# A change to a kernel

A Trainium2 kernel in Tile. Each change is traced through the code before it is run; then its result is given, and at the end why.

## The inputs

From the reference program:

~~~python
D_MODEL = 1024
BATCH = 1
SEQ = 512
DEPTH = 2
N_META = 16
EPS = 1e-6
A_HEADS = 4
A_WIDTH = D_MODEL
A_HEAD_DIM = A_WIDTH // A_HEADS
A_CHUNK = 64
B_WIDTH = D_MODEL
B_BLOCKS = 8
B_BLOCK_DIM = B_WIDTH // B_BLOCKS
B_CONV = 4
LRU_C = 8.0
C_HEADS = D_MODEL // 128
C_QK_DIM = D_MODEL // (2 * C_HEADS)
C_V_DIM = 2 * C_QK_DIM
ROT_DIM = C_QK_DIM // 4
ROPE_THETA = 500000.0
Q_BLOCK = 128
D_FF = 4 * D_MODEL
N_AB = (DEPTH + 1) // 2
N_C = DEPTH // 2
AB_SPLITS = [A_WIDTH, A_WIDTH, A_WIDTH, A_WIDTH, A_HEADS, A_HEADS, B_WIDTH, B_WIDTH]
AB_IN = sum(AB_SPLITS)
C_SPLITS = [C_HEADS * 2 * C_QK_DIM, C_HEADS * 2 * C_QK_DIM, C_HEADS * C_V_DIM]
C_IN = sum(C_SPLITS)
kernel_name = "hybrid_mlstm_rglru_diffattn_trunk"
~~~

The reference program's inputs, by name, type and shape:

~~~text
x: float32 [1, 512, 1024]
meta_tokens: float32 [16, 1024]
norm_mix: float32 [2, 1024]
norm_mlp: float32 [2, 1024]
norm_final: float32 [1024]
ab_w_in: float32 [1, 1024, 6152]
ab_if_bias: float32 [1, 8]
mlstm_norm: float32 [1, 1024]
lru_conv_w: float32 [1, 4, 1024]
lru_conv_b: float32 [1, 1024]
lru_w_r: float32 [1, 8, 128, 128]
lru_b_r: float32 [1, 1024]
lru_w_i: float32 [1, 8, 128, 128]
lru_b_i: float32 [1, 1024]
lru_lambda: float32 [1, 1024]
ab_w_out: float32 [1, 2048, 1024]
c_w_in: float32 [1, 1024, 3072]
c_lambda: float32 [1, 4, 64]
c_subln: float32 [1, 128]
c_w_out: float32 [1, 1024, 1024]
mlp_w1: float32 [2, 1024, 4096]
mlp_w2: float32 [2, 4096, 1024]
~~~

## The kernel

This version passes the check below. Parts that the changes do not touch are left out, as marked.

~~~python
import functools
import math
from contextlib import ExitStack
import numpy as np
import concourse.bass as bass
from concourse import mybir
from concourse.masks import make_identity
F32 = mybir.dt.float32
F32R = mybir.dt.float32r
AF = mybir.ActivationFunctionType
ALU = mybir.AluOpType
AX = mybir.AxisListType
P = 128
T = 528
NM = 16
NR = 512
HV = 264
KB = 8
EPS = 1e-6
LAM_INIT = 0.8 - 0.6 * math.exp(-0.3)
SB = [(0, 128), (128, 128), (256, 96), (352, 96), (448, 80)]
COFF = [0, 528, 928, 1200, 1376]
CTOT = 1456
KBLK = [(0, 72), (72, 72), (144, 128), (272, 128), (400, 128)]
NEG = -(2.0 ** 100)
OUT_K = (range(0, 6), range(6, 8))
SLOTS = ("s0 t2'", "s1 v'", "t3'", "s2 t0", "s3 t1", "o' f'")
O_PUMP = 4
GATE_AT = (0, 1, 4)
FILL = ((0, 1), (2, 3), (4,), (5, 6, 7))
U_HEAD = 0
U_GATE = 24
U_O = 25
U_LRU = 33
U_OUT0 = 49
U_MLP0 = 65
U_QKV = 129
U_OUT1 = 153
U_MLP1 = 161
N_UNIT = 225
HEAD_SEQ = (list(range(U_HEAD, U_HEAD + 6)) + [U_GATE] + [U_O + i for i in range(8)]
            + list(range(U_HEAD + 6, U_HEAD + 24)))
N_S = 31
BOOST = 400
C_NMIX0, C_NMIX1, C_NMLP0, C_NMLP1, C_NFIN, C_MN, C_CW, C_CB, C_BR, C_BI, C_LAM, C_SUB, C_IB, C_FB = (
    0, 8, 16, 24, 32, 40, 48, 80, 88, 96, 104, 112, 113, 114)
N_PK = 116
def trunk(tc, hT, wu, wri, pk, lv, rope, out, probe=None):
    nc = tc.nc
    ctx = ExitStack()
    def dump(name, ap):
        if probe and name in probe:
            nc.sync.dma_start(out=probe[name], in_=ap)
    with ctx:
        cp = ctx.enter_context(tc.tile_pool(name="cp", bufs=1))
        wr = ctx.enter_context(tc.tile_pool(name="wr", bufs=2))
        wp = ctx.enter_context(tc.tile_pool(name="wp", bufs=3))
        big = ctx.enter_context(tc.tile_pool(name="big", bufs=1))
        mmp = ctx.enter_context(tc.tile_pool(name="mmp", bufs=4, space=bass.MemoryType.PSUM))
        axp = ctx.enter_context(tc.tile_pool(name="axp", bufs=4, space=bass.MemoryType.PSUM))
        dr = ctx.enter_context(tc.tile_pool(name="dr", bufs=1, space=bass.MemoryType.DRAM))
        def mmt(name):
            return mmp.tile([P, 512], F32, tag="mm", name=name)
        def axt(name):
            return axp.tile([P, 512], F32, tag="ax", name=name)
        def sc(name, dt=F32, w=T):
            return big.tile([P, T], dt, tag="s", name=name, bufs=N_S)
        def xt(name):
            hi = big.tile([P, T], F32R, tag="x", name=name + "h", bufs=32)
            lo = big.tile([P, T], F32R, tag="x", name=name + "l", bufs=32)
            return hi, lo
        def sub(eng, o, a, b):
            eng.tensor_tensor(out=o, in0=a, in1=b, op=ALU.subtract)
        def split(hl, src, sl=slice(0, T), eng=None):
            nc.scalar.copy(hl[0][:, sl], src)
            sub(eng or nc.vector, hl[1][:, sl], src, hl[0][:, sl].bitcast(F32))
        pkt = cp.tile([P, N_PK], F32, name="pkt")
        nc.sync.dma_start(out=pkt, in_=pk)
        ones = cp.tile([P, P], F32, name="ones")
        nc.vector.memset(ones, 1.0)
        epsc = cp.tile([P, 1], F32, name="epsc")
        nc.vector.memset(epsc, EPS)
        def pc(c, n=1, rows=P):
            return pkt[:rows, c:c + n]
        def soon():
            return tc.high_priority(offset=BOOST)
        seq = list(range(N_UNIT)) + list(range(N_UNIT - 8, N_UNIT))
        ready = []
        lru_seq = []
        for pr in range(4):
            lru_seq += [U_LRU + 4 * pr + i for i in range(4)] + [U_OUT0 + i for i in FILL[pr]]
        seq[U_LRU:U_OUT0 + 8] = lru_seq
        seq[0:U_LRU] = HEAD_SEQ
        state = {"next": 0, "use": 0}
        def emit_load():
            i = state["next"]
            u = seq[i]
            raw = wr.tile([P, 1024], F32, tag="raw", name=f"raw{i}")
            nc.sync.dma_start(out=raw, in_=wu[u])
            wh = wp.tile([P, 1024], F32R, tag="wh", name=f"wh{i}")
            wl = wp.tile([P, 1024], F32R, tag="wl", name=f"wl{i}")
            with soon():
                nc.scalar.copy(wh, raw)
                sub(nc.gpsimd if U_QKV + 2 <= u < U_OUT1 + 2 else nc.vector, wl, raw, wh.bitcast(F32))
            ready.append((wh, wl))
            state["next"] += 1
        def get_w(u):
            while state["next"] <= min(state["use"] + 2, len(seq) - 1):
                emit_load()
            assert seq[state["use"]] == u
            state["use"] += 1
            return ready.pop(0)
        def unit_mm(u, x, lo=0, n=T, mid=None):
            wh, wl = get_w(u)
            cuts = [(lo, n)] if n <= 512 else [(0, HV), (HV, HV)]
            ps = [mmt(f"mm{u}") for _ in cuts]
            for k in range(KB):
                if k == KB // 2 and mid:
                    mid()
                c = slice(k * P, (k + 1) * P)
                for (w, xx, first, last) in ((wh, x[k][0], True, False), (wh, x[k][1], False, False),
                                             (wl, x[k][0], False, True)):
                    for p, (s, m) in zip(ps, cuts):
                        nc.tensor.matmul(p[:, :m], w[:, c], xx[:, s:s + m],
                                         start=(k == 0 and first), stop=(k == KB - 1 and last))
            return [(p[:, :m], slice(s, s + m)) for p, (s, m) in zip(ps, cuts)]
        queue = []
        def pump(n):
            for _ in range(min(n, len(queue))):
                queue.pop(0)()
        def rsq_of(dst, v, fn, le=False, after=None):
            y = fn("rqy")
            if le:
                if le == 2:
                    with tc.issue_after(after.ins):
                        pl = nc.scalar.preload_act_table_set("natural_log_exp_and_others")
                    with tc.issue_after(pl.ins):
                        nc.scalar.activation(out=y, in_=v, func=AF.Ln)
                else:
                    nc.scalar.activation(out=y, in_=v, func=AF.Ln)
                nc.scalar.activation(out=y, in_=y, func=AF.Exp, scale=-0.5)
            else:
                nc.scalar.activation(out=y, in_=v, func=AF.Abs_reciprocal_sqrt)
            a = fn("rqa")
            nc.scalar.activation(out=a, in_=y, func=AF.Square)
            nc.vector.scalar_tensor_tensor(out=a, in0=a, scalar=-0.5, in1=v, op0=ALU.mult, op1=ALU.mult)
            dst = y if dst is None else dst
            nc.vector.scalar_tensor_tensor(out=dst, in0=a, scalar=1.5, in1=y, op0=ALU.add, op1=ALU.mult)
            return dst
        def norm_x(h, gc, lo, tag, late=False):
            x = [xt(f"{tag}x{k}") for k in range(KB)]
            fin = []
            for k in range(KB):
                hk = h[:, k, lo:]
                fin_x = nc.scalar.activation(out=x[k][0][:, lo:], in_=hk, func=AF.Copy, scale=pc(gc + k))
                nc.vector.scalar_tensor_tensor(out=x[k][1][:, lo:], in0=hk, scalar=pc(gc + k),
                                               in1=x[k][0][:, lo:].bitcast(F32), op0=ALU.mult, op1=ALU.subtract)
                if not late:
                    norm_sq(h, lo, k, fin)
            return (x, fin_x) if late else (x, fin)
        def norm_sq(h, lo, k, fin):
            sq = sc("nsq")
            nc.scalar.activation(out=sq[:, lo:], in_=h[:, k, lo:], func=AF.Square)
            if 0 < k < KB - 1:
                nc.gpsimd.tensor_tensor(out=fin[0][:, lo:], in0=fin[0][:, lo:], in1=sq[:, lo:], op=ALU.add)
            else:
                fin.append(sq)
        def norm_r(terms, lo, tag, le=False):
            w = (T - lo) // 2
            ps = [axt("nps") for _ in range(2)]
            for i, t in enumerate(terms):
                for b in range(2):
                    nc.tensor.matmul(ps[b][:, :w], ones, t[:, lo + b * w:lo + (b + 1) * w],
                                     start=(i == 0), stop=(i == 1))
            v = sc("nv")
            for b in range(2):
                idn = nc.scalar.activation(out=v[:, lo + b * w:lo + (b + 1) * w], in_=ps[b][:, :w], func=AF.Identity,
                                     bias=epsc, scale=1.0 / 1024)
            rstd = big.tile([P, T], F32, tag="rstd", name=tag + "rstd", bufs=2)
            rsq_of(rstd[:, lo:], v[:, lo:], lambda nm: sc(nm)[:, lo:], le=le, after=idn)
            return rstd, v
        def norm_in(h, gc, lo, tag, le=False):
            x, terms = norm_x(h, gc, lo, tag)
            return x, *norm_r(terms, lo, tag, le)
        def log1p_half(y, fn):
            d = fn("ld")
            nc.vector.tensor_scalar(out=d, in0=y, scalar1=2.0, scalar2=None, op0=ALU.add)
            z = fn("lz")
            nc.vector.reciprocal(out=z, in_=d)
            nc.vector.tensor_tensor(out=z, in0=y, in1=z, op=ALU.mult)
            nc.vector.tensor_tensor(out=d, in0=z, in1=z, op=ALU.mult)
            q = fn("lq")
            nc.vector.tensor_scalar(out=q, in0=d, scalar1=1.0 / 17, scalar2=None, op0=ALU.mult)
            for c in (15, 13, 11, 9, 7, 5, 3):
                nc.vector.scalar_tensor_tensor(out=q, in0=q, scalar=1.0 / c, in1=d, op0=ALU.add, op1=ALU.mult)
            nc.vector.scalar_tensor_tensor(out=q, in0=q, scalar=1.0, in1=z, op0=ALU.add, op1=ALU.mult)
            return q
        h0 = big.tile([P, KB, T], F32, tag="h", name="h0")
        emit_load()
        for k in range(KB):
            nc.sync.dma_start(out=h0[:, k, :], in_=hT[:, k, :])
        ident = cp.tile([P, P], F32, name="ident")
        make_identity(nc, ident)
        onesr = cp.tile([P, P], F32R, name="onesr")
        nc.vector.tensor_copy(out=onesr, in_=ones)
        sq0 = []
        x, last_x = norm_x(h0, C_NMIX0, 0, "a", late=True)
        rsT = cp.tile([P, 5], F32, name="rsT")
        ksc = cp.tile([P, 5], F32, name="ksc")
        aT = cp.tile([P, 5, 4], F32, name="aT")
        crow = dr.tile([4, CTOT + T], F32, name="crow")
        so = big.tile([P, KB, T], F32, tag="h", name="so")
        ya = big.tile([P, KB, T], F32, tag="y", name="ya")
        halves = [(0, 256), (256, 272)]
        rstd = v0 = None
        CROW = [(0, 0), (1, 0), (2, 0), (2, 272), (1, 400)]
        def head(hd):
# ... lines 218 to 220 left out
            for w in range(2):
                for b in range(2):
                    hl_ = xt(f"qk{w}{b}")
                    ps = unit_mm(base + w * 2 + b, x)
                    with soon():
                        for p, t_ in ps:
                            nc.scalar.copy(hl_[0][:, t_], p)
                            sub(nc.vector, hl_[1][:, t_], p, hl_[0][:, t_].bitcast(F32))
                    qk.append(hl_)
                    if hd:
                        pump(2)
                    elif w == 0 and b == 0:
                        with tc.issue_after(last_x.ins):
                            for k in range(KB):
                                norm_sq(h0, 0, k, sq0)
                    elif w == 0 and b == 1:
                        rstd, v0 = norm_r(sq0, 0, "a")
            vr = []
            for b in range(2):
                ps = unit_mm(base + 4 + b, x)
                t = sc("vr")
                with soon():
                    for p, t_ in ps:
                        nc.scalar.copy(t[:, t_], p)
                vr.append(t)
                if hd:
                    pump(2)
            queue.extend(head_steps(hd, qk, vr))
        def head_steps(hd, qk, vr):
            st = {}
            def begin():
                st["cb"] = [sc(f"cb{i}") for i in range(3)]
                st["er"] = sc("erb")
                for J, (s0, sz) in enumerate(SB):
                    n = T - s0
                    nc.sync.dma_start(out=cb(J, P), in_=crow[hd:hd + 1, COFF[J]:COFF[J] + n].partition_broadcast(P))
                    dg = cb(J, sz)[:, :sz]
                    nc.gpsimd.affine_select(out=dg, in_=dg, pattern=[[1, sz]], compare_op=ALU.is_ge, fill=-1.0e30,
                                            base=0, channel_multiplier=-1)
                nc.sync.dma_start(out=st["er"], in_=crow[hd:hd + 1, CTOT:].partition_broadcast(P))
                st["v"] = [[sc(f"v{p}{i}", F32R) for i in range(3)] for p in "hl"]
            def cb(J, sz):
                i, o = CROW[J]
                return st["cb"][i][:sz, o:o + T - SB[J][0]]
            def vv(p, J, sz, b):
                o = (J % 2) * 256 + b * P
                return st["v"][p][J // 2][:sz, o:o + P]
            def vstep(J):
                s0, sz = SB[J]
                pv = axt("pv")
                o = (J % 2) * 256
                for b in range(2):
                    nc.tensor.transpose(pv[:sz, b * P:(b + 1) * P], vr[b][:, s0:s0 + sz], ident)
                th, tl = st["v"][0][J // 2][:sz, o:o + 256], st["v"][1][J // 2][:sz, o:o + 256]
                nc.scalar.activation(out=th, in_=pv[:sz, :256], func=AF.Copy, scale=rsT[:sz, J:J + 1])
                nc.vector.scalar_tensor_tensor(out=tl, in0=pv[:sz, :256], scalar=rsT[:sz, J:J + 1],
                                               in1=th.bitcast(F32), op0=ALU.mult, op1=ALU.subtract)
            def sd(p, J, sz):
                i, o = CROW[J]
                return st["sd"][p][i][:sz, o:o + T - SB[J][0]]
            def sstep(J):
                s0, sz = SB[J]
                if J == 0:
                    st["sd"] = [[sc(f"sd{p}{i}", F32R) for i in range(3)] for p in "hl"]
                n = T - s0
                dt_ = cb(J, sz)
                nc.scalar.activation(out=dt_, in_=dt_, func=AF.Exp, bias=aT[:sz, J, hd:hd + 1])
                for (t0, m) in ([(0, HV), (HV, HV)] if n == T else [(0, n)]):
                    pss = axt("pss")
                    for b in range(2):
                        for i, (kk, qq) in enumerate(((0, 0), (0, 1), (1, 0))):
                            nc.tensor.matmul(pss[:sz, :m], qk[2 + b][kk][:, s0:s0 + sz],
                                             qk[b][qq][:, s0 + t0:s0 + t0 + m],
                                             start=(b == 0 and i == 0), stop=(b == 1 and i == 2))
                    nc.vector.scalar_tensor_tensor(out=dt_[:, t0:t0 + m], in0=pss[:sz, :m], scalar=ksc[:sz, J:J + 1],
                                                   in1=dt_[:, t0:t0 + m], op0=ALU.mult, op1=ALU.mult)
                nc.scalar.copy(sd(0, J, sz), dt_)
                sub(nc.vector, sd(1, J, sz), dt_, sd(0, J, sz).bitcast(F32))
            def acc_mm(ps, t0, tn, terms):
                todo = [(J, s0, sz) for J, (s0, sz) in enumerate(SB) if s0 < t0 + tn]
                cnt = len(todo) * len(terms)
                i = 0
                for (J, s0, sz) in todo:
                    a = max(s0, t0)
                    for (lw, p) in terms:
                        nc.tensor.matmul(ps[:, a - t0:tn], lw(J, sz), sd(p, J, sz)[:, a - s0:t0 + tn - s0],
                                         start=(i == 0), stop=(i == cnt - 1))
                        i += 1
            def nstep(b):
                if b == 0:
                    st["ns"] = [sc(f"ns{i}") for i in range(2)]
                ns = st["ns"][b]
                for (t0, tn) in halves:
                    pnum = axt("pnum")
                    acc_mm(pnum, t0, tn, [(lambda J, sz: vv(0, J, sz, b), 0), (lambda J, sz: vv(0, J, sz, b), 1),
                                          (lambda J, sz: vv(1, J, sz, b), 0)])
                    nc.vector.tensor_tensor(out=ns[:, t0:t0 + tn], in0=pnum[:, :tn],
                                            in1=so[:, hd * 2 + b, t0:t0 + tn], op=ALU.mult)
            def dstep():
                dn = st["dn"] = sc("dn")
                for (t0, tn) in halves:
                    pden = axt("pden")
                    acc_mm(pden, t0, tn, [(lambda J, sz: onesr[:sz, :], 0), (lambda J, sz: onesr[:sz, :], 1)])
                    nc.scalar.activation(out=dn[:, t0:t0 + tn], in_=pden[:, :tn], func=AF.Square, scale=math.sqrt(EPS))
                nc.vector.tensor_tensor(out=dn, in0=dn, in1=st["er"], op=ALU.max)
                sq = st["sq"] = [sc(f"sq{b}") for b in range(2)]
                for b in range(2):
                    nc.scalar.activation(out=sq[b], in_=st["ns"][b], func=AF.Square)
                nc.gpsimd.tensor_tensor(out=sq[0], in0=sq[0], in1=sq[1], op=ALU.add)
            def fstep():
                dn, sq = st["dn"], st["sq"]
                for b in range(2):
                    pq = axt("pssq")
                    c = slice(b * HV, (b + 1) * HV)
                    nc.tensor.matmul(pq[:, :HV], ones, sq[0][:, c], start=True, stop=True)
                    nc.vector.scalar_tensor_tensor(out=dn[:, c], in0=pq[:, :HV], scalar=1.0 / 256, in1=dn[:, c],
                                                   op0=ALU.mult, op1=ALU.add)
                rs = rsq_of(None, dn, sc)
                for b in range(2):
                    nc.vector.scalar_tensor_tensor(out=ya[:, hd * 2 + b, :], in0=st["ns"][b],
                                                   scalar=pc(C_MN + hd * 2 + b), in1=rs, op0=ALU.mult, op1=ALU.mult)
# ... lines 342 to 352 left out
        for J, (s0, sz) in enumerate(SB):
            nc.tensor.matmul(psr[:sz, J:J + 1], rstd[0:1, s0:s0 + sz], ident[0:1, 0:1], start=True, stop=True)
        for J, (s0, sz) in enumerate(SB):
# ... lines 356 to 362 left out
        def gate_a():
# ... lines 364 to 366 left out
            fT = cp.tile([P, 20], F32, name="fT")
            lT = cp.tile([P, 20], F32, name="lT")
# ... lines 369 to 373 left out
            hl = log1p_half(lT, lambda nm: cp.tile([P, 20], F32, name=nm + "g"))
# ... lines 375 to 404 left out
        def gate_c():
            psa = axt("psa")
            for J, (s0, sz) in enumerate(SB):
                nc.tensor.matmul(psa[:sz, J * 4:J * 4 + 4], gt["ar"][:, s0:s0 + sz], ident[0:4, 0:4],
                                 start=True, stop=True)
            for J, (s0, sz) in enumerate(SB):
                nc.vector.tensor_copy(out=aT[:sz, J, :], in_=psa[:sz, J * 4:J * 4 + 4])
# ... lines 412 to 424 left out
        sp = cp.tile([P, 8], F32, name="sp")
        spn = cp.tile([P, 8], F32, name="spn")
        ta = cp.tile([P, 8], F32, name="ta")
        nc.scalar.activation(out=ta, in_=pc(C_LAM, 8), func=AF.Abs)
        nc.scalar.activation(out=ta, in_=ta, func=AF.Exp, scale=-1.0)
        hl2 = log1p_half(ta, lambda nm: cp.tile([P, 8], F32, name=nm))
        nc.vector.tensor_scalar(out=ta, in0=pc(C_LAM, 8), scalar1=-1.0, scalar2=0.0, op0=ALU.mult, op1=ALU.max)
        nc.vector.scalar_tensor_tensor(out=ta, in0=hl2, scalar=2.0, in1=ta, op0=ALU.mult, op1=ALU.add)
        nc.vector.tensor_scalar(out=sp, in0=ta, scalar1=-8.0, scalar2=None, op0=ALU.mult)
        nc.vector.tensor_scalar(out=spn, in0=ta, scalar1=8.0, scalar2=None, op0=ALU.mult)
        GC0 = math.sqrt(2.0 / math.pi)
        lru = {}
        def conv_in(b):
            i, pr = b % 2, b // 2
            if i == 0:
                rawg = wr.tile([P, 512], F32, tag="rawg", name="rawg", bufs=1)
                nc.sync.dma_start(out=rawg, in_=wri[pr])
                gw = sc("gh", F32R), sc("gl", F32R)
                split(gw, rawg, slice(0, 512))
                lru["gw"] = gw
            xb = sc("xb")
            ps = unit_mm(U_LRU + 4 * pr + i, x)
            with soon():
                for p, t in ps:
                    nc.vector.tensor_tensor(out=xb[:, t], in0=p, in1=rstd[:, t], op=ALU.mult)
            xc = sc("xc")
            nc.vector.tensor_scalar(out=xc, in0=xb, scalar1=pc(C_CW + 24 + b), scalar2=pc(C_CB + b),
                                    op0=ALU.mult, op1=ALU.add)
            for j in (2, 1, 0):
                d = 3 - j
                nc.vector.scalar_tensor_tensor(out=xc[:, d:], in0=xb[:, :T - d], scalar=pc(C_CW + 8 * j + b),
                                               in1=xc[:, d:], op0=ALU.mult, op1=ALU.add)
            sp_ = sc("xch", F32R), sc("xcl", F32R)
            split(sp_, xc)
            lru[b] = {"xc": xc, "sp": sp_, "gw": lru["gw"]}
        def gate_unit(b):
            i, pr = b % 2, b // 2
            ps2 = unit_mm(U_LRU + 4 * pr + 2 + i, x)
            g, t = sc("g"), sc("gt")
            with soon():
                for p, t_ in ps2:
                    nc.vector.tensor_tensor(out=g[:, t_], in0=p, in1=rstd[:, t_], op=ALU.mult)
            nc.scalar.activation(out=t, in_=g, func=AF.Square)
            nc.gpsimd.tensor_scalar(out=t, in0=t, scalar1=GC0 * 0.044715, scalar2=GC0, op0=ALU.mult, op1=ALU.add)
            nc.gpsimd.tensor_tensor(out=t, in0=t, in1=g, op=ALU.mult)
            nc.scalar.activation(out=t, in_=t, func=AF.Tanh)
            nc.vector.scalar_tensor_tensor(out=g, in0=t, scalar=1.0, in1=g, op0=ALU.add, op1=ALU.mult)
            lru[b]["g"] = g
        def gates(b):
# ... lines 474 to 478 left out
            for w in range(2):
                c = slice((2 * w + i) * P, (2 * w + i + 1) * P)
                o = sc(f"ri{w}")
                for a in range(2):
                    pg = axt("pg")
                    tk = slice(a * HV, (a + 1) * HV)
                    for t, (ww, xx) in enumerate(((gh, xch), (gh, xcl), (gl, xch))):
                        nc.tensor.matmul(pg[:, :HV], ww[:, c], xx[:, tk], start=(t == 0), stop=(t == 2))
                    lru["sig"] = nc.scalar.activation(out=o[:, tk], in_=pg[:, :HV], func=AF.Sigmoid,
                                                      bias=pc((C_BR, C_BI)[w] + b))
                d["ri"].append(o)
            nc.gpsimd.tensor_tensor(out=d["ri"][1], in0=d["ri"][1], in1=d["xc"], op=ALU.mult)
        def recur(pr):
            pair = [(2 * pr + i, lru.pop(2 * pr + i)) for i in range(2)]
            with tc.issue_after(lru["sig"].ins):
                for b, d in pair:
                    r = d["ri"][0]
                    d["a"], d["a2"] = sc("a_"), sc("a2")
                    nc.scalar.activation(out=d["a"], in_=r, func=AF.Exp, scale=sp[:, b:b + 1])
                    last = nc.scalar.activation(out=r, in_=r, func=AF.Tanh, scale=spn[:, b:b + 1])
                    nc.scalar.activation(out=d["a2"], in_=d["a"], func=AF.Square)
                    nc.vector.scalar_tensor_tensor(out=d["a2"], in0=d["a2"], scalar=1.0, in1=r, op0=ALU.add, op1=ALU.mult)
            for b, d in pair:
                with tc.issue_after(last.ins):
                    nc.scalar.activation(out=d["a2"], in_=d["a2"], func=AF.Sqrt)
                u = d["ri"][1]
                nc.vector.tensor_tensor(out=u, in0=u, in1=d["a2"], op=ALU.mult)
                hh = d["xc"]
                nc.vector.tensor_tensor_scan(out=hh, data0=d["a"], data1=u, initial=0.0, op0=ALU.mult, op1=ALU.add)
                nc.vector.scalar_tensor_tensor(out=yb[:, b, :], in0=d["g"], scalar=0.5, in1=hh, op0=ALU.mult, op1=ALU.mult)
        for pr in range(4):
            b = 2 * pr
            conv_in(b)
            pump(2)
# ... lines 513 to 516 left out
            if pr == 0:
# ... lines 518 to 521 left out
                h = big.tile([P, KB, T], F32, tag="h", name="h")
                for k in range(KB):
                    nc.sync.dma_start(out=h[:, k, :], in_=hT[:, k, :])
                def add_out(u, c, xx):
                    ps = unit_mm(u, xx)
                    with soon():
                        for p, t in ps:
                            nc.vector.tensor_tensor(out=h[:, c, t], in0=p, in1=h[:, c, t], op=ALU.add)
                yb = big.tile([P, KB, T], F32, tag="y", name="yb")
            gates(b)
            gate_unit(b + 1)
            add_out(U_OUT0 + FILL[pr][0], FILL[pr][0], yas)
            gates(b + 1)
            if pr == 3:
                recur(pr)
            for c in FILL[pr][1:]:
                add_out(U_OUT0 + c, c, yas)
            if pr < 3:
                recur(pr)
        dump("yb", yb)
        ybs = [xt(f"yb{k}") for k in range(KB)]
# ... lines 543 to 546 left out
        dump("h1", h)
        def mlp(u0, gc, lo, tag, last=None):
            n = T - lo
            mx, terms = norm_x(h, gc, lo, tag)
            for q in range(4):
                a = []
                for j in range(KB):
                    ps = unit_mm(u0 + q * 16 + j, mx, lo, n)
                    if q == j == 0:
                        rs, _ = norm_r(terms, lo, tag)
                    t = sc("rt")
                    for p, tk in ps:
                        nc.vector.scalar_tensor_tensor(out=t[:, tk], in0=p, scalar=0.0, in1=rs[:, tk],
                                                       op0=ALU.max, op1=ALU.mult)
                    nc.scalar.activation(out=t[:, lo:], in_=t[:, lo:], func=AF.Square)
                    a.append(xt(f"a{j}"))
                    split(a[j], t[:, lo:], slice(lo, T))
                if q == 3 and last:
                    for part in range(2):
                        s = NM + part * 256
                        for c in range(KB):
                            ps = unit_mm(u0 + q * 16 + 8 + c, a, s, 256)
                            nc.vector.tensor_tensor(out=h[:, c, s:s + 256], in0=ps[0][0], in1=h[:, c, s:s + 256],
                                                    op=ALU.add)
                            last(part, c, s)
                else:
                    for c in range(KB):
                        ps = unit_mm(u0 + q * 16 + 8 + c, a, lo, n)
                        for p, tk in ps:
                            nc.vector.tensor_tensor(out=h[:, c, tk], in0=p, in1=h[:, c, tk], op=ALU.add)
        mlp(U_MLP0, C_NMLP0, 0, "m")
        dump("h2", h)
        x, rstd, _ = norm_in(h, C_NMIX1, 0, "d", le=2)
# ... lines 580 to 583 left out
        lvt = cp.tile([1, 4, 64], F32, name="lvt")
        nc.sync.dma_start(out=lvt, in_=lv)
        lp = cp.tile([1, 2, 64], F32, name="lp")
        for i in range(2):
            nc.vector.tensor_tensor(out=lp[:, i, :], in0=lvt[:, 2 * i, :], in1=lvt[:, 2 * i + 1, :], op=ALU.mult)
        ls = cp.tile([1, 2], F32, name="ls")
        nc.vector.tensor_reduce(out=ls, in_=lp, axis=AX.X, op=ALU.add)
        nc.scalar.activation(out=ls, in_=ls, func=AF.Exp)
        lm = cp.tile([1, 1], F32, name="lm")
        sub(nc.vector, lm, ls[:, 0:1], ls[:, 1:2])
        nc.vector.tensor_scalar(out=lm, in0=lm, scalar1=LAM_INIT, scalar2=None, op0=ALU.add)
        psl = axt("psl")
        nc.tensor.matmul(psl[:, 0:1], ones[0:1, :], lm, start=True, stop=True)
        lam = cp.tile([P, 1], F32, name="lam")
        nc.vector.tensor_copy(out=lam, in_=psl[:, 0:1])
        mkf = cp.tile([P, P], F32, name="mkf")
# ... lines 600 to 602 left out
        mkr = cp.tile([P, P], F32R, name="mkr")
        nc.vector.tensor_copy(out=mkr, in_=mkf)
        idr = cp.tile([P, P], F32R, name="idr")
        nc.vector.tensor_copy(out=idr, in_=ident)
        gsub = cp.tile([P, 1], F32, name="gsub")
        nc.vector.tensor_scalar(out=gsub, in0=pc(C_SUB), scalar1=1.0 - LAM_INIT, scalar2=None, op0=ALU.mult)
        shuf = [i for i in range(32)]
        for i in range(8):
# ... lines 611 to 613 left out
        def slot(hd, i):
            for s in SLOTS[i].split():
                g = hd - 1 - s.count("'")
                if 0 <= g < 8:
                    steps[g][s.rstrip("'")]()
        def attend(hd):
            u = U_QKV + hd * 3
            rot = []
            for w in range(2):
                lo = NM if w == 0 else 0
                n = T - lo
                ps = unit_mm(u + w, x, lo, n, mid=lambda: slot(hd, 1 + 2 * w))
                raw, sh = sc("qr"), sc("qs")
                with soon():
                    for p, tk in ps:
                        nc.scalar.copy(raw[:, tk], p)
                nc.vector.stream_shuffle(out=sh[:, lo:], in_=raw[:, lo:], mask=shuf)
                nc.gpsimd.tensor_tensor(out=raw[:, lo:], in0=raw[:, lo:], in1=tb[0][:, lo:], op=ALU.mult)
                nc.vector.tensor_tensor(out=sh[:, lo:], in0=sh[:, lo:], in1=tb[1][:, lo:], op=ALU.mult)
                nc.vector.tensor_tensor(out=raw[:, lo:], in0=raw[:, lo:], in1=sh[:, lo:], op=ALU.add)
                hl_ = (sc("rh", F32R), sc("rl", F32R))
                split(hl_, raw[:, lo:], slice(lo, T))
                rot.append(hl_)
                slot(hd, 2 + 2 * w)
            vr = sc("vr1")
            steps.append(attn_steps(hd, rot, vr))
            ps = unit_mm(u + 2, x, mid=lambda: slot(hd, 5))
            with soon():
                for p, tk in ps:
                    nc.vector.tensor_tensor(out=vr[:, tk], in0=p, in1=rstd[:, tk], op=ALU.mult)
            slot(hd + 1, 0)
        def attn_steps(hd, rot, vr):
            (qH, qL), (kH, kL) = rot
            st = {}
            def vstep():
                st["v"] = vt = [[sc(f"v1{p}{i}", F32R) for i in range(2)] for p in "hl"]
                pvs = [axt("pv1"), axt("pv1")]
                for j, (s0, sz) in enumerate(KBLK):
                    c = slice((j % 4) * P, (j % 4 + 1) * P)
                    nc.tensor.transpose(pvs[j // 4][:sz, c], vr[:, s0:s0 + sz], ident)
                for (i, sz, c) in ((0, 72, slice(0, 256)), (0, P, slice(256, 512)), (1, P, slice(0, P))):
                    nc.scalar.copy(vt[0][i][:sz, c], pvs[i][:sz, c])
                    sub(nc.vector, vt[1][i][:sz, c], pvs[i][:sz, c], vt[0][i][:sz, c].bitcast(F32))
            def sstep(I):
                nk = NM + P * (I + 1)
                es = []
                ss = cp.tile([P, 4], F32, tag="ss", name="ss", bufs=4)
                mx = cp.tile([P, 4], F32, tag="mx", name="mx", bufs=4)
                for c in range(2):
                    pr = slice(64 * c, 64 * c + 64)
                    qs = slice(NM + I * P, NM + (I + 1) * P)
                    cuts = [(0, HV), (HV, HV)] if nk == T else [(0, nk)]
                    spans = [(axt("psc"), s0, m) for (s0, m) in cuts]
                    nb = cp.tile([P, 1], F32, tag=f"nb{c}", name=f"nb{c}", bufs=4)
                    e = sc(f"e{c}")
                    for r, (d, s0, m) in enumerate(spans):
                        for i, (a, b) in enumerate(((qH, kH), (qH, kL), (qL, kH))):
                            nc.tensor.matmul(d[:, :m], a[pr, qs], b[pr, s0:s0 + m], start=(i == 0),
                                             stop=(i == 2 and s0 + m != nk))
                        if s0 + m == nk:
                            nc.tensor.matmul(d[:, m - P:m], idr, mkr, start=False, stop=True)
                        nc.vector.tensor_reduce(out=mx[:, 2 * c + r:2 * c + r + 1], in_=d[:, :m], axis=AX.X, op=ALU.max)
                    if len(spans) == 2:
                        nc.vector.tensor_tensor(out=mx[:, 2 * c:2 * c + 1], in0=mx[:, 2 * c:2 * c + 1],
                                                in1=mx[:, 2 * c + 1:2 * c + 2], op=ALU.max)
                    nc.vector.tensor_scalar(out=nb, in0=mx[:, 2 * c:2 * c + 1], scalar1=-0.125, scalar2=None,
                                            op0=ALU.mult)
                    for r, (d, s0, m) in enumerate(spans):
                        nc.scalar.activation(out=e[:, s0:s0 + m], in_=d[:, :m], func=AF.Exp, bias=nb,
                                             scale=0.125, accum_out=ss[:, c + 2 * r:c + 2 * r + 1])
                    es.append(e)
                rs2 = cp.tile([P, 2], F32, tag="rs2", name="rs2", bufs=4)
                if nk == T:
                    nc.vector.tensor_tensor(out=ss[:, 0:2], in0=ss[:, 0:2], in1=ss[:, 2:4], op=ALU.add)
                nc.vector.reciprocal(out=rs2, in_=ss[:, 0:2])
                nc.vector.tensor_tensor(out=rs2[:, 1:2], in0=rs2[:, 1:2], in1=lam, op=ALU.mult)
                nc.vector.tensor_scalar(out=es[1][:, :nk], in0=es[1][:, :nk], scalar1=rs2[:, 1:2], scalar2=None,
                                        op0=ALU.mult)
                nc.vector.scalar_tensor_tensor(out=es[0][:, :nk], in0=es[0][:, :nk], scalar=rs2[:, 0:1],
                                               in1=es[1][:, :nk], op0=ALU.mult, op1=ALU.subtract)
                st[I] = es[0]
            def tstep(I):
                if I == 0:
                    st["pp"] = big.tile([P, 2, 1792], F32R, tag="y", name="pp")
                pp = st["pp"]
                pts = [axt("pt")] + ([axt("pt")] if I == 3 else [])
                for j in range(I + 2):
                    s0, sz = KBLK[j]
                    nc.tensor.transpose(pts[j // 4][:sz, (j % 4) * P:(j % 4 + 1) * P], st[I][:, s0:s0 + sz], ident)
                evs = [(pts[0][:72, :256].rearrange("p (a b) -> p a b", a=2),
                        lambda p: pp[:72, p, :1024].rearrange("p (a b) -> p a b", a=2)[:, :, I * P:(I + 1) * P])]
                if I == 1:
                    evs.append((pts[0][:, 256:384], lambda p: pp[:, p, 1024:1152]))
                if I >= 2:
                    evs.append((pts[0][:, 256:512].rearrange("p (a b) -> p a b", a=2),
                                lambda p: pp[:, p, 1024:1792].rearrange("p (a b) -> p a b", a=2)[:, :, (I - 1) * P:I * P]))
                if I == 3:
                    evs.append((pts[1][:, :P], lambda p: pp[:, p, 1408:1536]))
                for (src, dst) in evs:
                    nc.scalar.copy(dst(0), src)
                    sub(nc.vector, dst(1), src, dst(0).bitcast(F32))
            def ostep():
                pp, vt = st["pp"], st["v"]
                po = st["po"] = axt("po")
                i = 0
                for j, (s0, sz) in enumerate(KBLK):
                    q0 = max(0, j - 1) * P
                    o = (0, 512, 1024, 1536, 1408)[j]
                    c = slice((j % 4) * P, (j % 4 + 1) * P)
                    for (a, b) in ((0, 0), (0, 1), (1, 0)):
                        nc.tensor.matmul(po[:, q0:], vt[a][j // 4][:sz, c], pp[:sz, b, o:o + NR - q0],
                                         start=(i == 0), stop=(i == 14))
                        i += 1
                sq = st["sq"] = sc("osq")
                nc.scalar.activation(out=sq[:, :NR], in_=po, func=AF.Square)
            def fstep():
                po, sq = st["po"], st["sq"]
                pq = axt("poq")
                nc.tensor.matmul(pq, ones, sq[:, :NR], start=True, stop=True)
                v = sq
                nc.scalar.activation(out=v[:, :NR], in_=pq, func=AF.Identity, bias=epsc, scale=1.0 / P)
                ors = rsq_of(None, v[:, :NR], lambda nm: sc(nm)[:, :NR], le=True)
                nc.vector.scalar_tensor_tensor(out=ors, in0=po, scalar=gsub, in1=ors, op0=ALU.mult, op1=ALU.mult)
                split(co[hd], ors, slice(NM, T))
            f = functools.partial
            return {"s0": f(sstep, 0), "s1": f(sstep, 1), "s2": f(sstep, 2), "s3": f(sstep, 3), "t0": f(tstep, 0),
                    "t1": f(tstep, 1), "t2": f(tstep, 2), "t3": f(tstep, 3), "v": vstep, "o": ostep, "f": fstep}
        for hd in range(8):
            attend(hd)
        for i in range(1, 6):
            slot(8, i)
        for part, ks in enumerate(OUT_K):
            w = None
            for i, (c, k) in enumerate((c, k) for c in range(KB) for k in ks):
                if i % 8 == 0:
                    w = get_w(U_OUT1 + (6 if part else 0) + i // 8)
                    if part == 0 and i // 8 < 3:
                        slot(9, 2 * (i // 8))
                        slot(9, 2 * (i // 8) + 1)
                if k == ks[0]:
                    ps = mmt("mo")
                b = slice((i % 8) * P, (i % 8 + 1) * P)
                for j, (ww, xx) in enumerate(((0, 0), (0, 1), (1, 0))):
                    nc.tensor.matmul(ps, w[ww][:, b], co[k][xx][:, NM:],
                                     start=(k == ks[0] and j == 0), stop=(k == ks[-1] and j == 2))
                if k == ks[-1]:
                    with soon():
                        nc.vector.tensor_tensor(out=h[:, c, NM:], in0=ps, in1=h[:, c, NM:], op=ALU.add)
        dump("h3", h)
        fin = {}
        def final_part(part, c, s):
            hk = h[:, c, s:s + 256]
            if c == 0:
                fin["acc"] = sc("facc")
                fin["hg"] = []
                fin["ps"] = axt("fps")
            hg = sc("hg")
            fin["hg"].append(hg)
            if c == 0:
                nc.scalar.activation(out=fin["acc"][:, :256], in_=hk, func=AF.Square)
            else:
                sq = sc("fsq")
                nc.scalar.activation(out=sq[:, :256], in_=hk, func=AF.Square)
                if c < KB - 1:
                    nc.gpsimd.tensor_tensor(out=fin["acc"][:, :256], in0=fin["acc"][:, :256], in1=sq[:, :256], op=ALU.add)
            nc.scalar.activation(out=hg[:, :256], in_=hk, func=AF.Copy, scale=pc(C_NFIN + c))
            if c < KB - 1:
                return
            ps = fin["ps"]
            nc.tensor.matmul(ps[:, :256], ones, fin["acc"][:, :256], start=True, stop=False)
            nc.tensor.matmul(ps[:, :256], ones, sq[:, :256], start=False, stop=True)
            v = sc("fv")
            nc.scalar.activation(out=v[:, :256], in_=ps[:, :256], func=AF.Identity, bias=epsc, scale=1.0 / 1024)
            frs = sc("frs")
            rsq_of(frs[:, :256], v[:, :256], lambda nm: sc(nm)[:, :256])
            for k in range(KB):
                t = fin["hg"][k]
                eng = nc.gpsimd if k in (3, 7) else nc.vector
                eng.tensor_tensor(out=t[:, :256], in0=t[:, :256], in1=frs[:, :256], op=ALU.mult)
                (nc.sync if k % 2 else nc.scalar).dma_start(out=out[k * P:(k + 1) * P, part * 256:(part + 1) * 256],
                                                           in_=t[:, :256])
        mlp(U_MLP1, C_NMLP1, NM, "n", last=final_part)
def lay_out(x, meta_tokens, norm_mix, norm_mlp, norm_final, ab_w_in, ab_if_bias, mlstm_norm, lru_conv_w, lru_conv_b,
            lru_w_r, lru_b_r, lru_w_i, lru_b_i, lru_lambda, ab_w_out, c_w_in, c_lambda, c_subln, c_w_out,
            mlp_w1, mlp_w2):
    f = np.float32
    h = np.concatenate([meta_tokens, x[0]], axis=0)
    hT = np.ascontiguousarray(h.T.reshape(KB, P, T).transpose(1, 0, 2))
    w0 = ab_w_in[0]
    wu = np.zeros((N_UNIT, P, KB, P), f)
    def put(u, m):
        wu[u, :, :, :m.shape[1]] = m.reshape(KB, P, m.shape[1]).transpose(1, 0, 2)
# ... lines 806 to 831 left out
    blocks = [(c, k) for ks in OUT_K for c in range(8) for k in ks]
    for i, (c, k) in enumerate(blocks):
        wu[U_OUT1 + i // 8, :, i % 8, :] = c_w_out[0][k * P:(k + 1) * P, c * P:(c + 1) * P]
    wri = np.stack([np.concatenate([lru_w_r[0][2 * i], lru_w_r[0][2 * i + 1], lru_w_i[0][2 * i], lru_w_i[0][2 * i + 1]],
                                   axis=1) for i in range(4)])
    pk = np.zeros((P, N_PK), f)
    def cols(c, v):
        pk[:, c:c + v.size // P] = v.reshape(-1, P).T
# ... lines 840 to 854 left out
    inv = np.power(f(500000.0), -np.arange(0, 16, 2, dtype=f) / f(16)).astype(f)
    ang = np.arange(T, dtype=f)[:, None] * inv[None, :]
    cos, sin = np.cos(ang).astype(f), np.sin(ang).astype(f)
    rope = np.zeros((2, P, T), f)
    rope[0] = 1.0
    for c in range(2):
        o = 64 * c
        rope[0, o:o + 8], rope[0, o + 8:o + 16] = cos.T, cos.T
        rope[1, o:o + 8], rope[1, o + 8:o + 16] = -sin.T, sin.T
    return {"hT": hT, "wu": wu.reshape(N_UNIT, P, 1024), "wri": wri, "pk": pk, "lv": lv, "rope": rope}
def kernel(**inputs):
    import concourse.bacc as bacc
    import concourse.tile as tile
    from concourse.bass_utils import run_bass_kernel_spmd
    arrays = lay_out(**{k: np.asarray(v) for k, v in inputs.items()})
    nc = bacc.Bacc("TRN2", target_bir_lowering=False, num_devices=1)
    arrays = {k: np.ascontiguousarray(v) for k, v in arrays.items()}
    args = [nc.dram_tensor(k, v.shape, mybir.dt.from_np(v.dtype), kind="ExternalInput").ap()
            for k, v in arrays.items()]
    args.append(nc.dram_tensor("out", (1024, NR), F32, kind="ExternalOutput").ap())
    with tile.TileContext(nc) as tc:
        trunk(tc, *args)
    r = run_bass_kernel_spmd(nc, [arrays], core_ids=[0])
    return np.ascontiguousarray(r.results[0]["out"].T).reshape(1, NR, 1024)
~~~

## The check

Each version is built for the chip and then run in the instruction-level simulator with its race detector on. The run must end, and the outputs must be finite and agree with the reference within bounds. A version can fail by a data race, a semaphore race, a deadlock, NaN or inf, wrong values, a read of memory that it has not written, or a refusal by the build. The simulator fills memory that was never written with NaN and refuses most reads of bytes that still belong to an earlier tile. Tile gives a tile its slot at its first write; tiles of one tag take their slots in the order in which the code first writes them, while other ready work may be reordered; a deadlock over slots is found when the kernel is built. The race detector takes semaphore waits and drains, with what follows from them, as order. Queue order serves between TensorE's matmuls and transposes, except in the row-tile case below; on another engine it does not order a compute instruction's write after an earlier compute instruction's read, whatever the distance. It also counts as data races, when nothing orders them, two engines on one PSUM bank and 32-partition quadrant, reads included; two matmuls from different row tiles of one tiling mode into one bank and quadrant; and two Pool instructions in which different Q7 cores both read or both write the same 16 partitions, the cores being counted from each operand's start partition. A wait on an engine's compute instruction covers its earlier compute instructions. Most reads of SBUF or PSUM bytes last written under another tensor's name are refused, padding included.

## Change 1, to the kernel above

~~~diff
--- before.py
+++ after.py
@@ -42,6 +42,7 @@
             + list(range(U_HEAD + 6, U_HEAD + 24)))
 N_S = 31
 BOOST = 400
+AX2 = 2
 C_NMIX0, C_NMIX1, C_NMLP0, C_NMLP1, C_NFIN, C_MN, C_CW, C_CB, C_BR, C_BI, C_LAM, C_SUB, C_IB, C_FB = (
     0, 8, 16, 24, 32, 40, 48, 80, 88, 96, 104, 112, 113, 114)
 N_PK = 116
@@ -63,6 +64,8 @@
             return mmp.tile([P, 512], F32, tag="mm", name=name)
         def axt(name):
             return axp.tile([P, 512], F32, tag="ax", name=name)
+        def ax2():
+            return axp.tile([P, 1024], F32, tag="ax2", name="psc", bufs=AX2)
         def sc(name, dt=F32, w=T):
             return big.tile([P, T], dt, tag="s", name=name, bufs=N_S)
         def xt(name):
@@ -656,36 +659,47 @@
                     sub(nc.vector, vt[1][i][:sz, c], pvs[i][:sz, c], vt[0][i][:sz, c].bitcast(F32))
             def sstep(I):
                 nk = NM + P * (I + 1)
-                es = []
-                ss = cp.tile([P, 4], F32, tag="ss", name="ss", bufs=4)
-                mx = cp.tile([P, 4], F32, tag="mx", name="mx", bufs=4)
+                es = [sc("e0"), sc("e1")]
+                ss = cp.tile([P, 2], F32, tag="ss", name="ss", bufs=4)
+                mx = cp.tile([P, 2], F32, tag="mx", name="mx", bufs=4)
+                nb = cp.tile([P, 2], F32, tag="nb", name="nb", bufs=4)
+                rs2 = cp.tile([P, 2], F32, tag="rs2", name="rs2", bufs=4)
+                qs = slice(NM + I * P, NM + (I + 1) * P)
+                if I == 0:
+                    d = axt("psc")
+                    whole = d[:, :2 * nk].rearrange("p (c n) -> p c n", c=2)
+                    spans = [[(whole[:, c, :], 0, nk)] for c in range(2)]
+                    view = [(0, 2, whole)]
+                elif I < 3:
+                    d = ax2()
+                    whole = d.rearrange("p (c n) -> p c n", c=2)[:, :, :nk]
+                    spans = [[(whole[:, c, :], 0, nk)] for c in range(2)]
+                    view = [(0, 2, whole)]
+                else:
+                    ds = [ax2() for _ in range(2)]
+                    vs = [d.rearrange("p (r n) -> p r n", r=2)[:, :, :HV] for d in ds]
+                    spans = [[(v[:, r, :], r * HV, HV) for r in range(2)] for v in vs]
+                    view = [(0, 1, vs[0]), (1, 1, vs[1])]
                 for c in range(2):
                     pr = slice(64 * c, 64 * c + 64)
-                    qs = slice(NM + I * P, NM + (I + 1) * P)
-                    cuts = [(0, HV), (HV, HV)] if nk == T else [(0, nk)]
-                    spans = [(axt("psc"), s0, m) for (s0, m) in cuts]
-                    nb = cp.tile([P, 1], F32, tag=f"nb{c}", name=f"nb{c}", bufs=4)
-                    e = sc(f"e{c}")
-                    for r, (d, s0, m) in enumerate(spans):
+                    for (o, s0, m) in spans[c]:
                         for i, (a, b) in enumerate(((qH, kH), (qH, kL), (qL, kH))):
-                            nc.tensor.matmul(d[:, :m], a[pr, qs], b[pr, s0:s0 + m], start=(i == 0),
+                            nc.tensor.matmul(o, a[pr, qs], b[pr, s0:s0 + m], start=(i == 0),
                                              stop=(i == 2 and s0 + m != nk))
                         if s0 + m == nk:
-                            nc.tensor.matmul(d[:, m - P:m], idr, mkr, start=False, stop=True)
-                        nc.vector.tensor_reduce(out=mx[:, 2 * c + r:2 * c + r + 1], in_=d[:, :m], axis=AX.X, op=ALU.max)
-                    if len(spans) == 2:
-                        nc.vector.tensor_tensor(out=mx[:, 2 * c:2 * c + 1], in0=mx[:, 2 * c:2 * c + 1],
-                                                in1=mx[:, 2 * c + 1:2 * c + 2], op=ALU.max)
-                    nc.vector.tensor_scalar(out=nb, in0=mx[:, 2 * c:2 * c + 1], scalar1=-0.125, scalar2=None,
+                            nc.tensor.matmul(o[:, m - P:], idr, mkr, start=False, stop=True)
+                for (c, n, v) in view:
+                    nc.vector.tensor_reduce(out=mx[:, c:c + n], in_=v, axis=AX.X if n == 2 else AX.XY, op=ALU.max)
+                    nc.vector.tensor_scalar(out=nb[:, c:c + n], in0=mx[:, c:c + n], scalar1=-0.125, scalar2=None,
                                             op0=ALU.mult)
-                    for r, (d, s0, m) in enumerate(spans):
-                        nc.scalar.activation(out=e[:, s0:s0 + m], in_=d[:, :m], func=AF.Exp, bias=nb,
-                                             scale=0.125, accum_out=ss[:, c + 2 * r:c + 2 * r + 1])
-                    es.append(e)
-                rs2 = cp.tile([P, 2], F32, tag="rs2", name="rs2", bufs=4)
-                if nk == T:
-                    nc.vector.tensor_tensor(out=ss[:, 0:2], in0=ss[:, 0:2], in1=ss[:, 2:4], op=ALU.add)
-                nc.vector.reciprocal(out=rs2, in_=ss[:, 0:2])
+                for c in range(2):
+                    if I < 3:
+                        src, dst = spans[c][0][0], es[c][:, :nk]
+                    else:
+                        src, dst = vs[c], es[c].rearrange("p (r n) -> p r n", r=2)
+                    nc.scalar.activation(out=dst, in_=src, func=AF.Exp, bias=nb[:, c:c + 1], scale=0.125,
+                                         accum_out=ss[:, c:c + 1])
+                nc.vector.reciprocal(out=rs2, in_=ss)
                 nc.vector.tensor_tensor(out=rs2[:, 1:2], in0=rs2[:, 1:2], in1=lam, op=ALU.mult)
                 nc.vector.tensor_scalar(out=es[1][:, :nk], in0=es[1][:, :nk], scalar1=rs2[:, 1:2], scalar2=None,
                                         op0=ALU.mult)
~~~

### Trace

1. The diff, hunk by hunk.
   - Hunk 1 adds the constant `AX2 = 2`.
   - Hunk 2 adds `ax2()`, a `[P, 1024]` F32 tile of pool `axp`, tag `ax2`, `bufs=AX2`.
   - Hunk 3 rewrites `sstep(I)`. Both `e` tiles come first. `ss` and `mx` shrink from 4 to 2 columns, `nb0`/`nb1` become one `nb` of 2 columns, and `rs2` moves up.
   - Scores go to one `axt` for I=0, one `ax2` for I=1 and 2, and two `ax2` for I=3.
   - The reductions become one 3-D read per `view` entry, and each `Exp` becomes one instruction per `c`. The `ss` add and the `mx` merge go away.

2. Names and scratch sizes. Does anything still read `ss[:, 2:4]`, `mx[:, 1]` as a half-row value, `nb0` or `nb1`? The new lines read `ss`, `mx[:, c:c+n]` and `nb[:, c:c+1]` only. `reciprocal(out=rs2, in_=ss)` has 2 columns on both sides. Each `ss` column is written by the `accum_out` of its `c` before the reciprocal. The four scratch tags have `bufs=4`, and a `nb` tile holds 8 bytes per partition where `nb0` and `nb1` held 4 each. SBUF does not grow.

3. Shapes.
   - I=0: nk = 144, `d[:, :288]` as c=2, n=144. Both halves lie in the first 1152 bytes of one bank.
   - I=1: nk = 272. `d` of 1024 columns becomes two rows of 512, cut to 272. Row c starts at byte 2048·c, so each matmul output stays in one bank.
   - I=2: nk = 400, the same layout, and 400 ≤ 512.
   - I=3: nk = 528. Each `ds` tile has r=0 at column 0 and r=1 at column 512, each 264 wide. The spans are (0, 264) and (264, 264), and the mask goes to `o[:, 136:]`, 128 columns, only where 264 + 264 = 528.
   The `e` tile is `[P, 528]`, and its rearrange with r=2 gives rows of 264, matching the source.

4. Reductions and exponentials. For I<3, `in_` is `[P, 2, nk]` with `AX.X`, giving two values for `mx[:, 0:2]`. For I=3, `[P, 2, 264]` with `AX.XY` gives one value per `c`. These are the same maxima as before. The DVE reads PSUM in fp32, which is allowed. The `Exp` reads one operand across two banks; the Trainium skill (Advanced Engine Details and Errata) says that trn2 can read several PSUM banks with one instruction. The accumulated sum over both rows equals the old sum of two halves. The arithmetic holds.

5. Bank sharing for I=0. Do the matmuls of c=0 and c=1 meet in one bank? For c=0 the operands start at partition 0 with 64 rows. For c=1 they start at partition 64, which is another row tile of the same tiling mode. Both write all four quadrants of the single bank behind `d`. Between them stands the mask matmul `idr, mkr` with K=128, also on TensorE, and no other engine's access comes between the two halves, because the reduction now follows both. The old code gave each `c` its own `axt("psc")`, so its row tiles never shared a bank. The Trainium skill's page on PSUM says two TensorE writes from different row tiles into one bank and quadrant collide, and the check counts such pairs as data races, queue order not serving there. Whether the full-height matmul between them orders the pair is not settled by the printed lines, so this is a possible data race, met only if a program is built and simulated. As to values, c=1's `start=True` clears the bank's written-bits, but c=0's group has already stopped and its data stay.

6. The same question for I=1, 2 and 3. For I=1 and 2, c=0 is in the first bank of the tile and c=1 in the second. For I=3 each `c` has its own tile of two banks. No bank holds both row tiles, so that suspicion ends with I=0.

7. PSUM space. The pools are opened by
   `mmp = ... tc.tile_pool(name="mmp", bufs=4, space=bass.MemoryType.PSUM)` and
   `axp = ... tc.tile_pool(name="axp", bufs=4, space=bass.MemoryType.PSUM)`.
   No hunk touches either line.
   - Tag `mm`: 4 slots × 512 × 4 bytes = 4 × 2048 = 8192 bytes, 4 banks.
   - Tag `ax`: 4 slots × 2048 = 8192 bytes, 4 banks.
   - Tag `ax2`: 2 slots × 1024 × 4 = 2 × 4096 = 8192 bytes, 4 banks.
   The sum is 24576 bytes per partition, 12 banks. The Trainium skill's page on PSUM gives 8 banks of 2 KiB, 16384 bytes per partition. The kernel before the change already filled all 8.

8. Could `ax2` fit in the 8 banks in some other way?
   - The tag differs from `ax`, and without `offset=` only tiles of the same tag share slots, so `ax2` needs slots of its own.
   - `bufs=AX2` on the tile call sets the count for its tag, as `bufs=N_S` does for tag `s` in a pool opened with `bufs=1`. It does not lower the 4 slots of `ax`.
   - Both PSUM pools enter `ctx` at the top of `trunk` and stay open to its end. So no bank range is handed back before `sstep`.
   - Even a single `ax2` slot would make 10 banks.
   The excess is 4 whole banks, so no rounding removes it.

9. Remaining places. `es = [sc("e0"), sc("e1")]` names the tiles earlier, but a slot is given at first write, and the first writes are still the two `Exp` instructions in the order e0, e1. The order of tag `s` is kept. The left-out lines of `head`, `gates` and `lay_out` create no PSUM pool relevant to the sum: the three printed tags alone exceed the space.

10. Weighing. The possible row-tile conflict at I=0 needs a built program. The shortage of PSUM arises on every schedule and while the kernel is built: 12 banks are asked for where 8 exist. The expected first failure is a refusal by the build for lack of PSUM space, with the I=0 bank sharing ranked behind it.

Verdict before the run: the build refuses it (chance of passing: 3 in 100).

### Result

The version was refused by the build.

~~~text
ValueError: Not enough space for pool "axp" with 16 kb per partition, max_allocated=0 in MemoryType.PSUM. There was 4 banks left
  Pool allocated at kernel.py:61
  line 890, in kernel: trunk(tc, *args)
  line 55, in trunk: with ctx:
~~~

## Trying a fix

Step 7 found it: the 16 kb asked for "axp" is 8192 bytes of `ax` plus 8192 of `ax2`, against the 4 banks left by `mmp`. The counts must total eight banks. Step 5's I=0 sharing is mended too: each row tile gets its own bank.

~~~diff
--- before.py
+++ after.py
@@ -43,5 +43,5 @@
 N_S = 31
 BOOST = 400
-AX2 = 2
+AX2 = 1
 C_NMIX0, C_NMIX1, C_NMLP0, C_NMLP1, C_NFIN, C_MN, C_CW, C_CB, C_BR, C_BI, C_LAM, C_SUB, C_IB, C_FB = (
     0, 8, 16, 24, 32, 40, 48, 80, 88, 96, 104, 112, 113, 114)
@@ -58,6 +58,6 @@
         wp = ctx.enter_context(tc.tile_pool(name="wp", bufs=3))
         big = ctx.enter_context(tc.tile_pool(name="big", bufs=1))
-        mmp = ctx.enter_context(tc.tile_pool(name="mmp", bufs=4, space=bass.MemoryType.PSUM))
-        axp = ctx.enter_context(tc.tile_pool(name="axp", bufs=4, space=bass.MemoryType.PSUM))
+        mmp = ctx.enter_context(tc.tile_pool(name="mmp", bufs=3, space=bass.MemoryType.PSUM))
+        axp = ctx.enter_context(tc.tile_pool(name="axp", bufs=3, space=bass.MemoryType.PSUM))
         dr = ctx.enter_context(tc.tile_pool(name="dr", bufs=1, space=bass.MemoryType.DRAM))
         def mmt(name):
@@ -666,10 +666,5 @@
                 rs2 = cp.tile([P, 2], F32, tag="rs2", name="rs2", bufs=4)
                 qs = slice(NM + I * P, NM + (I + 1) * P)
-                if I == 0:
-                    d = axt("psc")
-                    whole = d[:, :2 * nk].rearrange("p (c n) -> p c n", c=2)
-                    spans = [[(whole[:, c, :], 0, nk)] for c in range(2)]
-                    view = [(0, 2, whole)]
-                elif I < 3:
+                if I < 3:
                     d = ax2()
                     whole = d.rearrange("p (c n) -> p c n", c=2)[:, :, :nk]
~~~

`mm` takes 3 banks, `ax` 3 and one `ax2` slot 2: exactly 8. The printed code holds at most two `mm` or two `ax` tiles at once. At I=3 the second `ax2` tile waits for the first one's `Exp`, which needs nothing from the second. A deadlock in left-out gate lines that hold more tiles, or a fault in the new 3-D reads, remains possible but less likely than a pass. Chance of passing: 82 in 100.

The patched version passed the check.

The run confirms that 3 + 3 + 2 banks fit and that no deadlock or race follows, in the simulator, not on a chip. The patch cures the fault and keeps the joint reads, giving up one slot each of `mm`, `ax` and `ax2` and the one-bank layout at I=0. "must total eight banks" is too strict: at most eight. Whether I=0 needed mending was not tested alone.

## Why change 1 failed

The deciding rules are that a partition has 8 PSUM banks of 2 KiB and that, without `offset=`, each tag of a pool has its own slots. Before the change, `mmp` and `axp` held one tag each and filled the banks exactly, so any further PSUM tag placed without `offset=` while both pools stay open had to be paid for by fewer slots elsewhere.

On a chip. The build refuses this version, so no program exists and nothing reaches a chip.

The trace in hindsight. The trace's verdict was right, by the right cause, and step 7 decided it. Step 8 rightly shut out slot sharing and early release. The doubt of step 5 stays open: both row tiles in one bank at I=0 never ran, and the patched version does not have it.

To carry over. When a change adds a PSUM tag or slots, or widens a PSUM tile into a further bank, and no tile is placed with `offset=`, add up slots times banks over every tag of every open PSUM pool and compare with 8, since a new tag shares no slots with the old one.
